# Conditioned transformer layer: retention, gated output, and 64-expert routed mixture

A Trainium2 kernel in raw Bass, and a series of changes to it. Each change is traced through the code, then its result is given.

The kernel drives TensorE, VectorE, ScalarE, gpsimd and sync as separate queues, ordered by semaphores that count tiles, steps and DMA increments. After the trunk and the routing, each of the 64 experts takes up to 64 token rows: gpsimd gathers them from `h2_rows`, TensorE, ScalarE and VectorE compute them, and gpsimd scatter-adds the result into `y_rows[0]` or `y_rows[1]`. An expert with more rows runs further blocks, numbered `u` across all experts, which use the single buffers `xg_f`, `xT_f`, `hid_f`, `hidT_f` and `yb_f` and add into `y_rows[2]`. The gather of the next further block is prefetched, and `f_scattered` counts 16 for the zero fill of `y_rows[2]` and 16 for each further scatter-add. At the end gpsimd loads the three `y_rows` tensors into `hTf`, `Fm` and `VG`.

## The inputs

The reference program's inputs, by name, type and shape:

~~~text
x_prompt: float32 [1, 128, 1024]
x_sample: float32 [1, 256, 1024]
state_ret_fwd: float32 [1, 1, 4, 128, 128]
state_ret_bwd: float32 [1, 1, 4, 128, 128]
c: float32 [1, 1024]
c_ctx: float32 [1024]
w_ada: float32 [1, 1024, 6144]
b_ada: float32 [1, 6144]
norm1_g: float32 [1, 1024]
norm2_g: float32 [1, 1024]
w_in: float32 [1, 1024, 5120]
ret_decay_fwd: float32 [1, 4]
ret_decay_bwd: float32 [1, 4]
ret_gn_g: float32 [1, 512]
w_four_out: float32 [1, 1024, 1024]
w_ret_out: float32 [1, 512, 1024]
w_out: float32 [1, 1024, 1024]
w_router: float32 [1, 1024, 64]
router_bias: float32 [1, 64]
w_exp_gate: float32 [1, 64, 1024, 256]
w_exp_up: float32 [1, 64, 1024, 256]
w_exp_down: float32 [1, 64, 256, 1024]
w_shared_gate: float32 [1, 1024, 256]
w_shared_up: float32 [1, 1024, 256]
w_shared_down: float32 [1, 256, 1024]
final_norm_g: float32 [1024]
~~~

## The kernel

This version passes the check below. Parts that the changes do not touch are left out, as marked.

~~~python
import numpy as np
import concourse.bass as bass
from concourse import mybir
from concourse.alu_op_type import AluOpType as ALU
from contextlib import ExitStack
F32 = mybir.dt.float32
BF16 = mybir.dt.bfloat16
I32 = mybir.dt.int32
ACT = mybir.ActivationFunctionType
AX = mybir.AxisListType
P = 128
D = 1024
KC = D // P
CTX, LAT = 128, 256
T = CTX + LAT
TT = T // P
H = 4
RW = H * P
G = 8
E = 64
EG = 8
TOPG = 4
ED = 256
SLOTS = 64
EPS = 1e-6
ROUTED_SCALE = 2.5
GRID_W = 64
ROPE_BASE = 10000.0
ROWS = 2 * T + P
BIG = 3.0e38
CELL = 2048
PIECE = 2 * CELL
NPIECE_SLOTS = 6
NSLOT = 4
EXPERT = 3 * CELL
FURTHER = 64
BANKS = 8
def constants():
# ... lines 39 to 60 left out
    parts["slot"] = np.tile(a(1, SLOTS + 1)[None], (P, 1))
    nr = T // SLOTS
    parts["tie"] = np.tile((a(EG)[None] < a(EG)[:, None]).astype(float).reshape(1, -1), (P, 1))
    parts["over"] = np.tile((SLOTS * a(1, nr))[None], (P, 1))
# ... lines 65 to 74 left out
def distances():
    delta = np.arange(3 * P)[None] - P - np.arange(P)[:, None]
    return np.concatenate([np.maximum(delta, 0), np.maximum(-delta, 0)], 1).astype(np.float32)
CONST_AT = constants()[1]
NCONST = max(b for _, b in CONST_AT.values())
PIECES = (["ada2", "ada3", "ada0", "ada1"] + [f"win{i}" for i in range(6)]
          + ["win6", "four0", "win7", "four1", "win8", "win9", "ret", "ada4", "ada5", "out0", "out1",
             "ada8", "ada9", "ada6", "ada7", "ada10", "ada11", "sgu", "sd"])
PIECE_AT = {name: n for n, name in enumerate(PIECES)}
def psum_tiles():
    out = []
    def mod(name):
        out.extend((f"{name}{j}", "V") for j in range(2))
        out.extend((f"{name}_row{c}{j}", "V" if name.startswith("sc") else "A") for c in range(2) for j in range(2))
# ... lines 89 to 126 left out
TILES = psum_tiles()
TILE_AT = {name: n for n, (name, _) in enumerate(TILES)}
TURN = {}
for _n, (_name, _eng) in enumerate(TILES):
    TURN[_name] = sum(e == _eng for _, e in TILES[:_n + 1])
LAST_READ = {f"ada{i}": f"{name}{i % 2}" for name, i0 in (("sh1", 0), ("sc1", 2), ("g1", 4), ("sh2", 6), ("sc2", 8), ("g2", 10))
# ... lines 133 to 136 left out
QUAD = 16
def trunk_kernel(nc, A, outs, consts, dists):
    y_prompt, y_sample, new_f, new_b = outs
    ctx = ExitStack()
    with ctx:
        def sb(name, shape, dt=F32):
            return ctx.enter_context(nc.sbuf_tensor(name, shape, dt))
        ring = sb("ring", [P, NSLOT * EXPERT])
        C = sb("consts_sb", [P, NCONST])
        x = sb("x", [P, TT, D])
        hT = sb("hT", [P, KC, T])
        U = sb("U", [P, 3072])
        Fm = sb("Fm", [P, 3072])
        VG = sb("VG", [P, 3072])
        QK = sb("QK", [P, 3072])
        DT = sb("DT", [P, H, 3 * P])
        MB = sb("MB", [P, 1024])
        S0 = sb("S0", [P, 2, H, P])
        AB = sb("AB", [P, 2, 768])
        work = sb("work", [P, 1024])
        small = sb("small", [P, 256])
        cond = sb("cond", [P, 2, KC])
        condr = sb("condr", [P, KC, 32])
        cbf = sb("cbf", [P, 2, P], BF16)
        idx = sb("idx", [P, E + FURTHER], I32)
        cw = sb("cw", [P, E + FURTHER])
        gather_rows = sb("gather_rows", [P, NSLOT], I32)
        scatter_rows = sb("scatter_rows", [P, NSLOT], I32)
        rows_further = sb("rows_further", [P, 2], I32)
        tab = sb("tab", [1, 2 * E + 2], I32)
        ps = [ctx.enter_context(nc.psum_tensor(f"bank{i}", [P, 512], F32)) for i in range(BANKS)]
        h2_rows = nc.dram_tensor("h2_rows", [ROWS, 512], F32, kind="Internal").ap()
        y_rows = [nc.dram_tensor(f"y_rows{n}", [ROWS, 512], F32, kind="Internal").ap() for n in range(3)]
        sems = {}
        def sem(name):
            if name not in sems:
                sems[name] = ctx.enter_context(nc.semaphore(name))
            return sems[name]
        def const(name, rows=P):
            a, b = CONST_AT[name]
            return C[0:rows, a:b]
        ident = const("ident")
        cols = const("cols")
        uT = U[:, :].rearrange("p (g t) -> p g t", g=G)
        q_nat = U[:, 0:1536].rearrange("p (t n) -> p t n", t=TT)
# ... lines 182 to 198 left out
        hst = small[:, 136:184].rearrange("p (n c) -> p n c", c=4)
        AB1 = AB[:, :, :].rearrange("p a b -> p (a b)")
        def rows_of(buf, at):
            return buf[:, at:at + 2048].rearrange("p (c n) -> p c n", c=2)
# ... lines 203 to 211 left out
        SECTION = {
            "sc1": (2, QK[:, 0:1024], QK[0:2, 1024:2048], QK[:, 2048:3072], rows_of(Fm, 0)),
            "sh1": (0, U[:, 0:1024], U[0:2, 1024:2048], None, rows_of(VG, 0)),
            "g1": (4, AB1[:, 0:1024], VG[0:2, 2048:3072], None, rows_of(VG, 0)),
            "sc2": (8, AB1[:, 0:1024], QK[0:2, 2048:3072], Fm[:, 2048:3072], rows_of(Fm, 0)),
            "sh2": (6, U[:, 2048:3072], DTf[0:2, 0:1024], None, rows_of(QK, 0)),
            "g2": (10, S0f[:, :], AB1[0:2, 0:1024], None, rows_of(U, 0)),
        }
        HN = {1: [Fm[:, 2048:3072], VG[:, 2048:3072], U[:, 2048:3072]],
              2: [VG[:, 0:1024], VG[:, 1024:2048], VG[:, 2048:3072]]}
        onehot = Fm[:, :].bitcast(BF16).rearrange("p (b c e s) -> p b c e s", b=2, c=TT, e=QUAD)
        hTf = hT[:, :, :].rearrange("p k t -> p (k t)")
        xg = [QK[:, 0:512], QK[:, 512:1024], hTf[:, 0:512], hTf[:, 512:1024]]
# ... lines 225 to 241 left out
        R = DTf.rearrange("p (n c e) -> p n c e", n=8, c=TT)
# ... lines 243 to 268 left out
        def piece(name):
            s = PIECE_AT[name] % NPIECE_SLOTS
            return ring[:, s * PIECE:(s + 1) * PIECE]
        def piece_landed(eng, name, parts=1):
            n = PIECE_AT[name]
            eng.wait_ge(sem(f"piece_slot{n % NPIECE_SLOTS}"), LANDED[name])
# ... lines 275 to 278 left out
        def expert(s):
            w = ring[:, s * EXPERT:(s + 1) * EXPERT]
            return (w[:, 0:CELL].rearrange("p (k f) -> p k f", k=KC),
                    w[:, CELL:2 * CELL].rearrange("p (k f) -> p k f", k=KC),
                    w[:, 2 * CELL:3 * CELL].rearrange("p (j d) -> p j d", j=2))
        def emptied(eng, name):
            eng.wait_ge(sem(f"emptied_{TILES[TILE_AT[name]][1]}"), TURN[name])
        def computed(eng, name):
            eng.wait_ge(sem("tile_done"), TILE_AT[name] + 1)
        for name in ("tile_done", "emptied_A", "emptied_V"):
            sem(name)
        block = ctx.enter_context(nc.Block())
        def stand_alone(eng, signal):
            eng.sem_inc(sem(signal), 1)
        def column(table, b):
            return table[:, b:b + 1] if isinstance(b, int) else table[:, bass.ds(b, 1)]
        def many(eng):
            eng.wait_ge(sem("table_ready"), 1)
            return eng.value_load(tab[0:1, 2 * E:2 * E + 1], min_val=0, max_val=1)
        def further_blocks(eng, e, block):
            n = eng.value_load(column(tab[0:1, :], e), min_val=0, max_val=T // SLOTS - 1)
            with eng.If(n > 0):
                first = eng.value_load(column(tab[0:1, :], e + E), min_val=0, max_val=FURTHER - T // SLOTS)
                with eng.Fori(0, n) as i:
                    block(first + i)
        def load_expert(sp, row, s):
            w = ring[:, s * EXPERT:(s + 1) * EXPERT]
            src = (lambda a: a[row:row + P, :]) if isinstance(row, int) else (lambda a: a[bass.ds(row, P), :])
            sp.dma_start(w[:, 0:CELL], src(w_eg)).then_inc(sem(f"gate_up_slot{s}"), 16)
            sp.dma_start(w[:, CELL:2 * CELL], src(w_eu)).then_inc(sem(f"gate_up_slot{s}"), 16)
            sp.dma_start(w[:, 2 * CELL:3 * CELL], src(w_ed)).then_inc(sem(f"down_slot{s}"), 16)
        @block.sync
        def _(sp):
# ... lines 312 to 345 left out
            for t in range(TT):
                sp.wait_ge(sem("out_ready"), t + 1)
                dst = y_prompt[0, :, :] if t == 0 else y_sample[0, (t - 1) * P:t * P, :]
                sp.dma_start(dst, x[:, t, :]).then_inc(sem("out_written"), 16)
            sp.wait_ge(sem("out_written"), 16 * TT)
        def gather(pool, b, s):
            nc.gpsimd.tensor_copy(gather_rows[:, s:s + 1], column(idx, b)).then_inc(sem("gather_rows_ready"), 1)
            pool.wait_ge(sem("gather_rows_ready"), b + 1)
            stand_alone(pool, "pool_passed")
            pool.indirect_dma_start(xg[s], None, h2_rows, bass.IndirectOffsetOnAxis(gather_rows[:, s:s + 1], 0),
                                    bounds_check=ROWS - 1).then_inc(sem(f"gathered{s}"), 16)
        def scatter_add(pool, b, s):
            nc.gpsimd.tensor_copy(scatter_rows[:, s:s + 1], column(idx, b)).then_inc(sem("scatter_rows_ready"), 1)
            pool.wait_ge(sem("scatter_rows_ready"), b + 1)
            pool.wait_ge(sem("y_ready"), b + 1)
            if not (isinstance(b, int) and b < 2):
                pool.wait_ge(sem(f"scattered{s % 2}"), (b - s % 2) * 8)
            stand_alone(pool, "pool_passed")
            pool.indirect_dma_start(y_rows[s % 2], bass.IndirectOffsetOnAxis(scatter_rows[:, s:s + 1], 0), yb[s], None,
                                    bounds_check=ROWS - 1, compute_op=ALU.add).then_inc(sem(f"scattered{s % 2}"), 16)
        @block.gpsimd
        def _(pool):
            pool.dma_start(C[:, :], consts).then_inc(sem("consts_in"), 16)
            pool.dma_start(cond[:, 0, :], A["c_ctx"].rearrange("(p k) -> p k", p=P)).then_inc(sem("cond_in"), 16)
            pool.dma_start(cond[:, 1, :], A["c"].rearrange("o (p k) -> (o p) k", p=P)).then_inc(sem("cond_in"), 16)
            def bias_rows(name):
                i, _, bias, gain, _ = SECTION[name]
                pool.dma_start(bias, b_ada[0:1, i * 512:i * 512 + D].broadcast_to([2, D])).then_inc(sem(f"{name}_bias_in"), 16)
                if gain is not None:
                    g = A["norm1_g"] if name == "sc1" else A["norm2_g"]
                    pool.dma_start(gain, g[0:1, :].broadcast_to([P, D])).then_inc(sem(f"{name}_bias_in"), 16)
            bias_rows("sc1")
            bias_rows("sh1")
            pool.dma_start(x[:, 0, :], A["x_prompt"][0, :, :]).then_inc(sem("x_in"), 16)
            pool.dma_start(x[:, 1:3, :], A["x_sample"][0, :, :].rearrange("(t p) d -> p t d", p=P)).then_inc(sem("x_in"), 16)
            pool.dma_start(dist, dists).then_inc(sem("dist_in"), 16)
            pool.dma_start(dec[:, 0:4], A["ret_decay_fwd"][0:1, :].broadcast_to([P, H])).then_inc(sem("decay_in"), 16)
            pool.dma_start(dec[:, 4:8], A["ret_decay_bwd"][0:1, :].broadcast_to([P, H])).then_inc(sem("decay_in"), 16)
            pool.dma_start(S0[:, 0, :, :], A["state_ret_fwd"][0, 0].rearrange("h d e -> d h e")).then_inc(sem("state_in"), 16)
            pool.dma_start(S0[:, 1, :, :], A["state_ret_bwd"][0, 0].rearrange("h d e -> d h e")).then_inc(sem("state_in"), 16)
            pool.dma_start(gn_col, A["ret_gn_g"].rearrange("o (h p) -> (o p) h", p=P), allow_slow_non_contiguous=True).then_inc(sem("gn_in"), 16)
            pool.dma_start(bias_row[:, :], A["router_bias"][0:1, :].broadcast_to([P, E])).then_inc(sem("router_in"), 16)
            nc.gpsimd.memset(AB1[:, 0:512], 0.0).then_inc(sem("zeros"), 1)
            pool.wait_ge(sem("zeros"), 1)
            pool.dma_start(h2_rows[2 * T:ROWS, :], AB1[:, 0:512]).then_inc(sem("pads_written"), 16)
            for n in range(3):
                pool.dma_start(y_rows[n].rearrange("(n p) c -> p n c", p=P),
                               AB1[:, 0:512].unsqueeze(1).broadcast_to([P, ROWS // P, 512])).then_inc(sem("pads_written" if n < 2 else "f_scattered"), 16)
            pool.wait_ge(sem("pads_written"), 48)
            pool.wait_ge(sem("f_scattered"), 16)
            emptied(pool, "state1")
            pool.dma_start(new_f[0, 0].rearrange("h d e -> d h e"), state_sb[:, 0, :, :]).then_inc(sem("states_written"), 16)
            pool.dma_start(new_b[0, 0].rearrange("h d e -> d h e"), state_sb[:, 1, :, :]).then_inc(sem("states_written"), 16)
            pool.wait_ge(sem("states_written"), 32)
            computed(pool, "retT2")
            bias_rows("g1")
            computed(pool, "ro7")
            pool.dma_start(wr, A["w_router"].rearrange("o (p k) e -> (o p) k e", p=P)).then_inc(sem("router_in"), 16)
            bias_rows("sc2")
            bias_rows("sh2")
            computed(pool, "sc2_row11")
            bias_rows("g2")
            for t in range(TT):
                pool.wait_ge(sem("h2_ready"), t + 1)
                pool.dma_start(h2_rows[2 * t * P:2 * (t + 1) * P, :].rearrange("(p j) n -> p (j n)", j=2),
                               HN[2][t]).then_inc(sem("h2_written"), 16)
            for t in range(TT):
                emptied(pool, f"sd{t}1")
                pool.dma_start(y_rows[0][2 * t * P:2 * (t + 1) * P, :].rearrange("(p j) n -> p (j n)", j=2),
                               ysh).then_inc(sem("y_started"), 16)
                pool.wait_ge(sem("y_started"), 16 * (t + 1))
            pool.dma_start(fin_g, A["final_norm_g"].rearrange("(o n) -> o n", o=1).broadcast_to([P, D])).then_inc(sem("fin_in"), 16)
            pool.wait_ge(sem("h2_written"), 16 * TT)
            pool.wait_ge(sem("index_ready"), 5)
            emptied(pool, "sd21")
            for b in range(NSLOT):
                gather(pool, b, b)
            pool.wait_ge(sem("further_index_ready"), 1)
            pool.wait_ge(sem("table_ready"), 1)
            def gather_further(u):
                nc.gpsimd.tensor_copy(rows_further[:, 0:1], column(idx, u + E)).then_inc(sem("f_gather_ready"), 1)
                pool.wait_ge(sem("f_gather_ready"), u + 1)
                stand_alone(pool, "pool_passed")
                pool.indirect_dma_start(xg_f, None, h2_rows, bass.IndirectOffsetOnAxis(rows_further[:, 0:1], 0),
                                        bounds_check=ROWS - 1).then_inc(sem("f_gathered"), 16)
            def further(e):
                def block(u):
                    pool.wait_ge(sem("f_tokens_used"), u + 1)
                    stand_alone(pool, "pool_passed")
                    gather_further(u + 1)
                    pool.wait_ge(sem("f_scattered"), u * 16 + 16)
                    stand_alone(pool, "pool_passed")
                    nc.gpsimd.tensor_copy(rows_further[:, 1:2], column(idx, u + E)).then_inc(sem("rows_further_ready"), 1)
                    pool.wait_ge(sem("rows_further_ready"), u + 1)
                    pool.wait_ge(sem("f_y_ready"), u + 1)
                    stand_alone(pool, "pool_passed")
                    pool.indirect_dma_start(y_rows[2], bass.IndirectOffsetOnAxis(rows_further[:, 1:2], 0), yb_f, None,
                                            bounds_check=ROWS - 1, compute_op=ALU.add).then_inc(sem("f_scattered"), 16)
                further_blocks(pool, e, block)
            def step(b, s):
                if not (isinstance(b, int) and b + NSLOT >= E):
                    pool.wait_ge(sem("tokens_used"), b + 1)
                    stand_alone(pool, "pool_passed")
                    gather(pool, b + NSLOT, s)
                if not (isinstance(b, int) and b + 1 >= E):
                    further(b + 1)
                scatter_add(pool, b, s)
            gather_further(0)
            further(0)
            for b in range(NSLOT):
                step(b, b)
            with pool.Fori(1, E // NSLOT - 1) as i:
                for s in range(NSLOT):
                    step(i * NSLOT + s, s)
            for b in range(E - NSLOT, E):
                step(b, b % NSLOT)
            for n in range(2):
                pool.wait_ge(sem(f"scattered{n}"), 8 * E)
            total = pool.value_load(tab[0:1, 2 * E + 1:2 * E + 2], min_val=0, max_val=FURTHER - T // SLOTS)
            pool.wait_ge(sem("f_gathered"), total * 16 + 16)
            pool.wait_ge(sem("f_scattered"), total * 16 + 16)
            stand_alone(pool, "pool_passed")
            for t in range(TT):
                for n, dst in enumerate((hTf, Fm, VG)):
                    pool.dma_start(dst[:, t * D:(t + 1) * D],
                                   y_rows[n][2 * t * P:2 * (t + 1) * P, :].rearrange("(p j) n -> p (j n)", j=2)).then_inc(sem(f"y_in{t}"), 16)
        @block.tensor
        def _(pe):
            mm = nc.tensor.matmul
            turn = [0]
            def bank(name):
                n = TILE_AT[name]
                assert n == turn[0], (name, TILES[turn[0]])
                turn[0] += 1
                if n >= BANKS:
                    before, eng = TILES[n - BANKS]
                    pe.wait_ge(sem(f"emptied_{eng}"), TURN[before])
                return ps[n % BANKS]
            def done(ins):
                ins.then_inc(sem("tile_done"), 1)
            def section(name):
# ... lines 487 to 496 left out
                for c in range(2):
                    for j in range(2):
                        o = bank(f"{name}_row{c}{j}")
                        done(mm(o[:, :], cols[:, 9 + c:10 + c].broadcast_to([P, P]), row[:, j * 512:(j + 1) * 512], start=True, stop=True))
            pe.wait_ge(sem("consts_in"), 16)
            pe.wait_ge(sem("cond_ready"), 2)
# ... lines 503 to 516 left out
            def features(tile, w, m, rhs, kc):
                o = bank(tile)
                for k in range(kc):
                    ins = mm(o[:, 0:T], w[:, k, m * P:(m + 1) * P], rhs[:, k, :], start=(k == 0), stop=(k == kc - 1))
                done(ins)
# ... lines 522 to 723 left out
            with pe.If(more > 0):
                for q in range(1, FURTHER // QUAD):
                    index_products(o, E // QUAD + q, M6X, q * QUAD).then_inc(sem("more_index"), 1)
                pe.wait_ge(sem("more_index_out"), 1)
            pe.nop()
            def tokens(b, s, turn):
                par = s % 2
                pe.wait_ge(sem(f"gathered{s}"), turn)
                if not (isinstance(b, int) and b < 2):
                    pe.wait_ge(sem("xT_ready"), b - 1)
                for k in range(4):
                    ins = nc.tensor.transpose(ps[4 + par][:, k * P:(k + 1) * P], xg[s][:, k * P:(k + 1) * P], ident)
                ins.then_inc(sem("tokens_used"), 1)
# ... lines 737 to 748 left out
            def hidden_T(b, par):
                pe.wait_ge(sem("hid_ready"), b + 1)
                if not (isinstance(b, int) and b < 2):
                    pe.wait_ge(sem("hidT_ready"), b - 1)
                stand_alone(pe, "pe_passed")
                for j in range(2):
                    ins = nc.tensor.transpose(ps[6 + par][:, j * SLOTS:(j + 1) * SLOTS], hid[par][SLOTS:P, j:ED:2], ident[SLOTS:P, SLOTS:P])
                ins.then_inc(sem("hidT_done"), 1)
# ... lines 757 to 767 left out
            def further(e, i, s):
                par = s % 2
                wg, wu, wd = expert(s)
                def block(u):
                    pe.wait_ge(sem("f_gathered"), u * 16 + 16)
                    pe.wait_ge(sem("xT_ready"), e + 1)
                    for k in range(4):
                        ins = nc.tensor.transpose(ps[4 + par][:, k * P:(k + 1) * P], xg_f[:, k * P:(k + 1) * P], ident)
                    ins.then_inc(sem("f_tokens_used"), 1)
                    pe.wait_ge(sem("f_xT_ready"), u + 1)
                    pe.wait_ge(sem(f"gate_up_slot{s}"), i * 32 + 32)
                    pe.wait_ge(sem(f"down_slot{s}"), i * 16 + 16)
                    if not (isinstance(e, int) and e < 2):
                        pe.wait_ge(sem("y_ready"), e - 1)
                    stand_alone(pe, "pe_passed")
                    for k in range(KC):
                        lhs = xT_f[:, k % 4, (k // 4) * SLOTS:(k // 4 + 1) * SLOTS]
                        mm(ps[par][0:SLOTS, 0:ED], lhs, wg[:, k, :], start=(k == 0), stop=(k == KC - 1))
                        ins = mm(ps[par][SLOTS:P, 0:ED], lhs, wu[:, k, :], start=(k == 0), stop=(k == KC - 1))
                    ins.then_inc(sem("f_gate_up_done"), 1)
                    pe.wait_ge(sem("f_hid_ready"), u + 1)
                    stand_alone(pe, "pe_passed")
                    for j in range(2):
                        ins = nc.tensor.transpose(ps[6 + par][:, j * SLOTS:(j + 1) * SLOTS], hid_f[SLOTS:P, j:ED:2], ident[SLOTS:P, SLOTS:P])
                    ins.then_inc(sem("f_hidT_done"), 1)
                    pe.wait_ge(sem("f_hidT_ready"), u + 1)
                    for j in range(2):
                        mm(ps[2 + par][0:SLOTS, :], hidT_f[:, j, :], wd[:, j, 0:512], start=(j == 0), stop=(j == 1))
                        ins = mm(ps[2 + par][SLOTS:P, :], hidT_f[:, j, :], wd[:, j, 512:1024], start=(j == 0), stop=(j == 1))
                    ins.then_inc(sem("f_down_done"), 1)
                further_blocks(pe, e, block)
            def step(b, i, s, more):
                further(b, i, s)
                gate_up(b, s, i * 32 + 32)
                if more:
                    tokens(b + 1, (s + 1) % NSLOT, i * 16 + (32 if s == NSLOT - 1 else 16))
                if not (isinstance(b, int) and b == 0):
                    down(b - 1, (s - 1) % NSLOT, i * 16 + (16 if s else 0))
                hidden_T(b, s % 2)
# ... lines 807 to 816 left out
        def _(act):
            chain = [0]
            turns = [0]
            def link(ins):
                chain[0] += 1
                ins.then_inc(sem("act_chain"), 1)
                act.wait_ge(sem("act_chain"), chain[0])
            def tile(name):
                act.wait_ge(sem("tile_done"), TILE_AT[name] + 1)
                return ps[TILE_AT[name] % BANKS]
            def emptied_by(ins, name):
                assert TURN[name] == turns[0] + 1, name
                turns[0] += 1
                ins.then_inc(sem("emptied_A"), 1)
            def spread(name):
                rows = SECTION[name][4]
                for c in range(2):
                    for j in range(2):
                        n = f"{name}_row{c}{j}"
                        o = tile(n)
                        emptied_by(nc.scalar.copy(rows[:, c, j * 512:(j + 1) * 512], o[:, :]), n)
            act.wait_ge(sem("cond_in"), 32)
            for c in range(2):
                nc.scalar.activation(condr[:, :, c::2], cond[:, c, :].unsqueeze(2).broadcast_to([P, KC, 16]), ACT.Silu).then_inc(sem("cond_ready"), 1)
            act.wait_ge(sem("x_in"), 32)
            for t in range(TT):
# ... lines 843 to 855 left out
            def hT_half(n):
                for t in range(TT):
                    name = f"h{n}T{t}0"
                    o = tile(name)
                    emptied_by(nc.scalar.copy(hT[:, 0:4, t * P:(t + 1) * P], o[:, :].rearrange("p (k t) -> p k t", k=4)), name)
# ... lines 861 to 884 left out
            for kind in ("gf", "gr"):
                for m in range(KC):
                    n = m + (KC if kind == "gr" else 0)
                    if n >= 2:
                        emptied(act, f"{'fo' if n - 2 < KC else 'ro'}{(n - 2) % KC}")
                    o = tile(f"{kind}{m}")
                    emptied_by(nc.scalar.activation(tmpg[:, m % 2, :], o[:, 0:T], ACT.Sigmoid), f"{kind}{m}")
# ... lines 892 to 924 left out
            o = tile("further")
            emptied_by(nc.scalar.copy(further_sb[:, 0:QUAD, :], o[:, 0:QUAD * 6].rearrange("p (e n) -> p e n", n=6)), "further")
            act.wait_ge(sem("index_ready"), 5)
            act.wait_ge(sem("further_index_ready"), 1)
            act.wait_ge(sem("table_ready"), 1)
            def silu(b, par):
                act.wait_ge(sem("gate_up_done"), b + 1)
                if not (isinstance(b, int) and b < 2):
                    act.wait_ge(sem("hid_ready"), b - 1)
                nc.scalar.activation(sg[par][SLOTS:P, :], ps[par][0:SLOTS, 0:ED], ACT.Silu).then_inc(sem("silu_ready"), 1)
            def outputs(b, s):
                act.wait_ge(sem("down_done"), b + 1)
                if not (isinstance(b, int) and b < NSLOT):
                    act.wait_ge(sem(f"scattered{s % 2}"), (b - s % 2) * 8 - 16)
                nc.scalar.activation(yb[s], ps[2 + s % 2][:, :], ACT.Copy, scale=column(cw, b)).then_inc(sem("y_ready"), 1)
            def further(e, par):
                def block(u):
                    act.wait_ge(sem("f_gate_up_done"), u + 1)
                    nc.scalar.activation(sg_f[SLOTS:P, :], ps[par][0:SLOTS, 0:ED], ACT.Silu).then_inc(sem("f_silu_ready"), 1)
                    act.wait_ge(sem("f_down_done"), u + 1)
                    act.wait_ge(sem("f_scattered"), u * 16 + 16)
                    nc.scalar.activation(yb_f, ps[2 + par][:, :], ACT.Copy, scale=column(cw, u + E)).then_inc(sem("f_y_ready"), 1)
                further_blocks(act, e, block)
            def step(b, s):
                further(b, s % 2)
                silu(b, s % 2)
                if not (isinstance(b, int) and b == 0):
                    outputs(b - 1, (s - 1) % NSLOT)
            for b in range(2 * NSLOT):
                step(b, b % NSLOT)
            with act.Fori(2, E // NSLOT) as i:
                for s in range(NSLOT):
                    step(i * NSLOT + s, s)
            outputs(E - 1, (E - 1) % NSLOT)
            for t in range(TT):
                act.wait_ge(sem("x2_ready"), t + 1)
# ... lines 961 to 964 left out
        def _(dve):
# ... lines 966 to 968 left out
            def link(ins):
                chain[0] += 1
                ins.then_inc(sem("vec_chain"), 1)
                dve.wait_ge(sem("vec_chain"), chain[0])
            def tile(name):
                dve.wait_ge(sem("tile_done"), TILE_AT[name] + 1)
                return ps[TILE_AT[name] % BANKS]
            def emptied_by(ins, name):
                assert TURN[name] == turns[0] + 1, name
                turns[0] += 1
                ins.then_inc(sem("emptied_V"), 1)
            def section(name):
                _, row, bias, gain, rows = SECTION[name]
                for j in range(2):
# ... lines 983 to 986 left out
                    if j == 0:
                        dve.wait_ge(sem(f"{name}_bias_in"), 16 if gain is None else 32)
                    v.tensor_tensor(row[0:2, cut], row[0:2, cut], bias[:, cut], ALU.add).then_inc(sem(f"{name}_row"), 1)
                if gain is not None:
# ... lines 991 to 1017 left out
            for c in range(6):
                d = 0 if c in (0, 1, 4) else H
                ins = v.tensor_scalar(pw[:, c, :], lg[:, d:d + H], cols[:, c:c + 1], None, ALU.mult)
                if c < 5:
# ... lines 1022 to 1029 left out
            def modulate(n, scale, shift):
                dve.wait_ge(sem("emptied_V"), TURN[f"{scale}_row11"])
                rs, rh = SECTION[scale][4], SECTION[shift][4]
                for t in range(TT):
                    c = 0 if t == 0 else 1
                    link(v.scalar_tensor_tensor(work[:, :], x[:, t, :], rstd[:, t:t + 1], rs[:, c, :], ALU.mult, ALU.mult))
                    v.tensor_tensor(HN[n][t].rearrange("p (k q) -> p k q", k=KC), work[:, :].rearrange("p (q k) -> p k q", k=KC),
                                    rh[:, c, :].rearrange("p (q k) -> p k q", k=KC), ALU.add).then_inc(sem(f"h{n}_ready"), 1)
                    dve.wait_ge(sem(f"h{n}_ready"), t + 1)
            def hT_half(n):
                for t in range(TT):
                    name = f"h{n}T{t}1"
                    o = tile(name)
                    ins = v.tensor_copy(hT[:, 4:8, t * P:(t + 1) * P], o[:, :].rearrange("p (k t) -> p k t", k=4))
                    emptied_by(ins, name)
            section("sc1")
            section("sh1")
            dve.wait_ge(sem("emptied_A"), TURN["sh1_row11"])
            modulate(1, "sc1", "sh1")
            hT_half(1)
            dve.wait_ge(sem("f_scattered"), 16)
            dve.wait_ge(sem("pads_written"), 48)
            for g in range(G):
                a = AB[:, g % 2, :]
                if g >= 2:
                    dve.wait_ge(sem("tile_done"), TILE_AT[f"pos{g - 2}"] + 1)
                o = tile(f"chan{g}a")
                emptied_by(v.tensor_copy(a[:, 0:512], o[:, :]), f"chan{g}a")
                o = tile(f"chan{g}b")
                emptied_by(v.tensor_copy(a[:, 512:768], o[:, 0:256]), f"chan{g}b")
            for name, nat in (("q", q_nat), ("k", k_nat)):
                for t in range(TT):
                    o = tile(f"{name}{t}")
                    if t == 0:
                        emptied_by(v.tensor_copy(nat[:, 0, :], o[:, :]), f"{name}{t}")
                        continue
                    cos = const("rope_cos")[:, (t - 1) * P:t * P]
                    sin = const("rope_sin")[:, (t - 1) * P:t * P]
                    cosb = cos.unsqueeze(1).broadcast_to([P, H, P])
                    sin4 = sin.rearrange("p (a b f) -> p a b f", a=2, b=2)
                    src = o[:, :].rearrange("p (h a b f) -> p h a b f", h=H, a=2, b=2)
                    dst = work[:, 0:512].rearrange("p (h a b f) -> p h a b f", h=H, a=2, b=2)
                    for s in range(2):
                        link(v.tensor_tensor(dst[:, :, :, s, :], src[:, :, :, 1 - s, :],
                                             sin4[:, :, s, :].unsqueeze(1).broadcast_to([P, H, 2, 32]), ALU.mult))
                    ins = v.tensor_tensor(work[:, 512:1024].rearrange("p (h n) -> p h n", h=H), o[:, :].rearrange("p (h n) -> p h n", h=H), cosb, ALU.mult)
                    emptied_by(ins, f"{name}{t}")
# ... lines 1077 to 1083 left out
            for d in range(2):
                v.tensor_tensor(kw[:, d, :].rearrange("p (h n) -> p h n", h=H), k_nat[:, 0, :].rearrange("p (h n) -> p h n", h=H),
                                pw[:, 4 + d, :].unsqueeze(2).broadcast_to([P, H, P]), ALU.mult).then_inc(sem("kw_ready"), 1)
            dve.wait_ge(sem("kw_ready"), 2)
            o = tile("sc_ctx")
# ... lines 1089 to 1094 left out
            hn = lambda a: a.rearrange("p (h n) -> p h n", h=H)
            spread4 = lambda a: a.unsqueeze(2).broadcast_to([P, H, P])
            for t in range(TT):
                ow, sq = work[:, 0:512], work[:, 512:1024]
# ... lines 1099 to 1204 left out
            link(v.reciprocal(rg[:, 732:735], ws))
            v.scalar_tensor_tensor(r_w, r_w, ROUTED_SCALE, rg[:, 732:735].unsqueeze(2).broadcast_to([P, TT, E]), ALU.mult, ALU.mult).then_inc(sem("w_ready"), 1)
            dve.wait_ge(sem("w_ready"), 1)
            def brings(table, weights, done):
                v.tensor_copy(table[:, :, :, 1], cols[:, 8:9].unsqueeze(1).broadcast_to([P, TT, E]))
                v.memset(table[:, :, :, 2], 1.0)
                for t in range(TT):
                    v.memset(table[:, t, :, 0], float(P * (t - TT)))
                link(v.tensor_copy(table[:, :, :, 3], weights))
                link(v.tensor_tensor(r_x, weights, table[:, :, :, 3], ALU.subtract))
                link(v.tensor_copy(table[:, :, :, 4], r_x))
                link(v.tensor_tensor(r_x, r_x, table[:, :, :, 4], ALU.subtract))
                v.tensor_copy(table[:, :, :, 5], r_x).then_inc(sem(done), 1)
                dve.wait_ge(sem(done), 1)
# ... lines 1219 to 1226 left out
            dve.wait_ge(sem("rank_ready"), 1)
            emptied_by(v.memset(minus_slots, -float(SLOTS)), "rank")
            cnt = rg[0:E, 256:257]
            o = tile("count")
# ... lines 1231 to 1235 left out
            def onehots(q, ranks, at):
                if q >= 2:
                    dve.wait_ge(sem("onehot_used"), q - 1)
                for t in range(TT):
                    ins = v.tensor_tensor(onehot[:, q % 2, t, :, :],
                                          ranks[:, t, at:at + QUAD].unsqueeze(2).broadcast_to([P, QUAD, SLOTS]),
                                          const("slot").unsqueeze(1).broadcast_to([P, QUAD, SLOTS]), ALU.is_equal)
                ins.then_inc(sem("onehot_ready"), 1)
            onehots(0, r_rank, 0)
            o = tile("start")
            emptied_by(v.tensor_copy(before_n, o[0:E, 0:1]), "start")
            dve.wait_ge(sem("emptied_V"), turns[0])
            v.scalar_tensor_tensor(end_n, before_n, 1.0, further_n, ALU.add, ALU.add).then_inc(sem("start_ready"), 1)
            slots = const("slot", E)
            v.tensor_scalar(since, slots, -1.0, before_n, ALU.add, ALU.is_ge).then_inc(sem("mine_ready"), 1)
            dve.wait_ge(sem("start_ready"), 1)
            dve.wait_ge(sem("mine_ready"), 1)
            v.scalar_tensor_tensor(mine, slots, end_n, since, ALU.is_lt, ALU.mult).then_inc(sem("mine_ready"), 1)
            dve.wait_ge(sem("mine_ready"), 2)
            v.scalar_tensor_tensor(rounds, slots, before_n, mine, ALU.subtract, ALU.mult).then_inc(sem("mine_ready"), 1)
            onehots(1, r_rank, QUAD)
            o = tile("table")
            link(v.tensor_copy(tab[0:1, 0:2 * E], o[0:1, 0:2 * E]))
            emptied_by(v.tensor_tensor(total, o[0:1, E - 1:E], tab[0:1, 2 * E - 1:2 * E], ALU.add), "table")
            dve.wait_ge(sem("emptied_V"), turns[0])
            link(v.tensor_copy(tab[0:1, 2 * E + 1:2 * E + 2], total))
            v.tensor_scalar(tab[0:1, 2 * E:2 * E + 1], total, float(QUAD), None, ALU.is_ge).then_inc(sem("table_ready"), 1)
            o = tile("rank_x")
            emptied_by(v.tensor_copy(rank_x, o[:, 0:TT * FURTHER].rearrange("p (t e) -> p t e", t=TT)), "rank_x")
            o = tile("w_x")
            emptied_by(v.tensor_copy(w_x, o[:, 0:TT * FURTHER].rearrange("p (t e) -> p t e", t=TT)), "w_x")
            for q in range(2, E // QUAD):
                onehots(q, r_rank, q * QUAD)
            dve.wait_ge(sem("emptied_V"), turns[0])
            brings(M6X, w_x, "m6x_ready")
            onehots(E // QUAD, rank_x, 0)
            def rows_and_weights(src, at, n, done):
                a, b = work[:, 512:512 + n], work[:, 640:640 + n]
                v.tensor_tensor(a, src[:, :, 0], src[:, :, 1], ALU.add).then_inc(sem(done), 1)
                v.tensor_scalar(b, src[:, :, 2], cols[:, 7:8], cols[:, 6:7], ALU.mult, ALU.add).then_inc(sem(done), 1)
                dve.wait_ge(sem(done), 2)
                v.scalar_tensor_tensor(idx[:, at:at + n], a, 2.0, b, ALU.mult, ALU.add).then_inc(sem(done), 1)
                dve.wait_ge(sem(done), 3)
                v.tensor_tensor(a, src[:, :, 3], src[:, :, 4], ALU.add).then_inc(sem(done), 1)
# ... lines 1280 to 1284 left out
            dve.wait_ge(sem("emptied_A"), TURN["further"])
            rows_and_weights(further_sb[:, 0:QUAD, :], E, QUAD, "further_first_ready")
            more = many(dve)
            with dve.If(more > 0):
                for q in range(1, FURTHER // QUAD):
                    if q > 1:
                        dve.wait_ge(sem("more_index"), q - 1)
                    for t in range(TT):
                        ins = v.tensor_tensor(onehot[:, q % 2, t, :, :],
                                              rank_x[:, t, q * QUAD:(q + 1) * QUAD].unsqueeze(2).broadcast_to([P, QUAD, SLOTS]),
                                              const("slot").unsqueeze(1).broadcast_to([P, QUAD, SLOTS]), ALU.is_equal)
                    ins.then_inc(sem("onehot_ready"), 1)
                dve.wait_ge(sem("more_index"), FURTHER // QUAD - 1)
                v.tensor_copy(further_sb[:, QUAD:, :], ps[TILE_AT["further"] % BANKS][:, QUAD * 6:FURTHER * 6].rearrange("p (e n) -> p e n", n=6)).then_inc(sem("more_index_out"), 1)
                dve.wait_ge(sem("more_index_out"), 1)
                rows_and_weights(further_sb[:, QUAD:, :], E + QUAD, FURTHER - QUAD, "further_rest_ready")
            v.memset(work[:, 0:1], 0.0).then_inc(sem("further_index_ready"), 1)
            def tokens(b, par):
                dve.wait_ge(sem("tokens_used"), b + 1)
                if not (isinstance(b, int) and b < 2):
                    dve.wait_ge(sem("gate_up_done"), b - 1)
                v.tensor_copy(xT[par], ps[4 + par][:, :].rearrange("p (k s) -> p k s", k=4)).then_inc(sem("xT_ready"), 1)
            def hidden(b, par):
                dve.wait_ge(sem("silu_ready"), b + 1)
                if not (isinstance(b, int) and b < 2):
                    dve.wait_ge(sem("hidT_done"), b - 1)
                v.tensor_tensor(hid[par][SLOTS:P, :], sg[par][SLOTS:P, :], ps[par][SLOTS:P, 0:ED], ALU.mult).then_inc(sem("hid_ready"), 1)
            def hidden_T(b, par):
                dve.wait_ge(sem("hidT_done"), b + 1)
                if not (isinstance(b, int) and b < 2):
                    dve.wait_ge(sem("down_done"), b - 1)
                v.tensor_copy(hidT[par], ps[6 + par][:, 0:2 * SLOTS].rearrange("p (j s) -> p j s", j=2)).then_inc(sem("hidT_ready"), 1)
            def further(e, par):
                def block(u):
                    dve.wait_ge(sem("f_tokens_used"), u + 1)
                    v.tensor_copy(xT_f, ps[4 + par][:, :].rearrange("p (k s) -> p k s", k=4)).then_inc(sem("f_xT_ready"), 1)
                    dve.wait_ge(sem("f_silu_ready"), u + 1)
                    v.tensor_tensor(hid_f[SLOTS:P, :], sg_f[SLOTS:P, :], ps[par][SLOTS:P, 0:ED], ALU.mult).then_inc(sem("f_hid_ready"), 1)
                    dve.wait_ge(sem("f_hidT_done"), u + 1)
                    v.tensor_copy(hidT_f, ps[6 + par][:, 0:2 * SLOTS].rearrange("p (j s) -> p j s", j=2)).then_inc(sem("f_hidT_ready"), 1)
                further_blocks(dve, e, block)
            def step(b, s, more):
                further(b, s % 2)
                if more:
                    tokens(b + 1, (s + 1) % 2)
                hidden(b, s % 2)
                hidden_T(b, s % 2)
# ... lines 1332 to 1354 left out
_INS = ["x_prompt", "x_sample", "state_ret_fwd", "state_ret_bwd", "c", "c_ctx", "w_ada", "b_ada", "norm1_g", "norm2_g",
# ... lines 1356 to 1358 left out
_OUTS = [(1, CTX, D), (1, LAT, D), (1, 1, H, P, P), (1, 1, H, P, P)]
def kernel(**inputs):
# ... lines 1361 to 1364 left out
    for name in _INS:
        a = np.ascontiguousarray(inputs[name])
        arrays[f"in_{name}"] = a
        args[name] = nc.dram_tensor(f"in_{name}", a.shape, mybir.dt.from_np(a.dtype), kind="ExternalInput").ap()
    table = constants()[0]
    arrays["in_consts"] = table
    consts = nc.dram_tensor("in_consts", table.shape, F32, kind="ExternalInput").ap()
    arrays["in_dists"] = distances()
    dists = nc.dram_tensor("in_dists", (P, 6 * P), F32, kind="ExternalInput").ap()
    outs = [nc.dram_tensor(f"out_{i}", shape, F32, kind="ExternalOutput").ap() for i, shape in enumerate(_OUTS)]
# ... lines 1375 to 1378 left out
~~~

## The check

Each version is built for the chip and then run in the instruction-level simulator with its race detector on. The run must end, and the outputs must be finite and agree with the reference within bounds. A version can fail by a data race (a PSUM bank conflict among them), a semaphore race, a deadlock, NaN or inf, wrong values, a read of memory that it has not written, or a refusal by the build. The simulator fills memory that was never written with NaN and refuses most reads of bytes that still belong to an earlier tile.

## Change 1, to the kernel above

~~~diff
--- before.py
+++ after.py
@@ -461,10 +461,6 @@
                 step(b, b % NSLOT)
             for n in range(2):
                 pool.wait_ge(sem(f"scattered{n}"), 8 * E)
-            total = pool.value_load(tab[0:1, 2 * E + 1:2 * E + 2], min_val=0, max_val=FURTHER - T // SLOTS)
-            pool.wait_ge(sem("f_gathered"), total * 16 + 16)
-            pool.wait_ge(sem("f_scattered"), total * 16 + 16)
-            stand_alone(pool, "pool_passed")
             for t in range(TT):
                 for n, dst in enumerate((hTf, Fm, VG)):
                     pool.dma_start(dst[:, t * D:(t + 1) * D],
~~~

The change deletes, at the end of the gpsimd queue, the load of `total`, the waits on `f_gathered` and `f_scattered`, and the `stand_alone` after them. Two things are to be checked: whether every scatter-add into `y_rows[2]` has landed before its rows are read into `VG`, and whether the last gather into `xg_f` is ordered before any later write to the bytes it fills.

In `step`, `further(b + 1)` comes ahead of `scatter_add(b, s)`. The last call, `further(63)`, is made in the step of expert 62, so the scatter-adds of experts 62 and 63 are issued on the gpsimd queue behind every further block. They raise `scattered0` and `scattered1`, and the loop that remains waits for `8 * E` = 512 on each, which is all 32 scatter-adds of 16. The Trainium skill's page "DMA: Bandwidth & Descriptors" states that a DMA generated by gpsimd gets one increment from each of the 16 engines, and that an increment lands only after every earlier write of its engine. At 512 every scatter-add into `y_rows[2]` has therefore landed before the load into `VG`.

`gather_further(0)` is issued before `further(0)`, and each later gather is issued inside a block as `gather_further(u + 1)`. The last gather thus also precedes the scatter-adds of 62 and 63 on the same engines, so its writes into `xg_f` have landed at 512. The DMAs into `hTf`, `Fm` and `VG` stand behind both waits.

Verdict: it passes the check.

Result: the version passed the check.

## Change 2, on top of change 1

~~~diff
--- before.py
+++ after.py
@@ -162,8 +162,8 @@
         cw = sb("cw", [P, E + FURTHER])
         gather_rows = sb("gather_rows", [P, NSLOT], I32)
         scatter_rows = sb("scatter_rows", [P, NSLOT], I32)
-        rows_further = sb("rows_further", [P, 2], I32)
-        tab = sb("tab", [1, 2 * E + 2], I32)
+        rows_further = sb("rows_further", [P, 1], I32)
+        tab = sb("tab", [1, 2 * E + 1], I32)
         ps = [ctx.enter_context(nc.psum_tensor(f"bank{i}", [P, 512], F32)) for i in range(BANKS)]
         h2_rows = nc.dram_tensor("h2_rows", [ROWS, 512], F32, kind="Internal").ap()
         y_rows = [nc.dram_tensor(f"y_rows{n}", [ROWS, 512], F32, kind="Internal").ap() for n in range(3)]
@@ -390,9 +390,8 @@
             pool.dma_start(h2_rows[2 * T:ROWS, :], AB1[:, 0:512]).then_inc(sem("pads_written"), 16)
             for n in range(3):
                 pool.dma_start(y_rows[n].rearrange("(n p) c -> p n c", p=P),
-                               AB1[:, 0:512].unsqueeze(1).broadcast_to([P, ROWS // P, 512])).then_inc(sem("pads_written" if n < 2 else "f_scattered"), 16)
-            pool.wait_ge(sem("pads_written"), 48)
-            pool.wait_ge(sem("f_scattered"), 16)
+                               AB1[:, 0:512].unsqueeze(1).broadcast_to([P, ROWS // P, 512])).then_inc(sem("pads_written"), 16)
+            pool.wait_ge(sem("pads_written"), 64)
             emptied(pool, "state1")
             pool.dma_start(new_f[0, 0].rearrange("h d e -> d h e"), state_sb[:, 0, :, :]).then_inc(sem("states_written"), 16)
             pool.dma_start(new_b[0, 0].rearrange("h d e -> d h e"), state_sb[:, 1, :, :]).then_inc(sem("states_written"), 16)
@@ -422,25 +421,19 @@
                 gather(pool, b, b)
             pool.wait_ge(sem("further_index_ready"), 1)
             pool.wait_ge(sem("table_ready"), 1)
-            def gather_further(u):
-                nc.gpsimd.tensor_copy(rows_further[:, 0:1], column(idx, u + E)).then_inc(sem("f_gather_ready"), 1)
-                pool.wait_ge(sem("f_gather_ready"), u + 1)
-                stand_alone(pool, "pool_passed")
-                pool.indirect_dma_start(xg_f, None, h2_rows, bass.IndirectOffsetOnAxis(rows_further[:, 0:1], 0),
-                                        bounds_check=ROWS - 1).then_inc(sem("f_gathered"), 16)
             def further(e):
                 def block(u):
-                    pool.wait_ge(sem("f_tokens_used"), u + 1)
+                    nc.gpsimd.tensor_copy(rows_further[:, :], column(idx, u + E)).then_inc(sem("rows_further_ready"), 1)
+                    pool.wait_ge(sem("rows_further_ready"), u + 1)
                     stand_alone(pool, "pool_passed")
-                    gather_further(u + 1)
+                    pool.indirect_dma_start(xg_f, None, h2_rows, bass.IndirectOffsetOnAxis(rows_further[:, :], 0),
+                                            bounds_check=ROWS - 1).then_inc(sem("f_gathered"), 16)
+                    pool.wait_ge(sem("f_y_ready"), u + 1)
+                    stand_alone(pool, "pool_passed")
+                    pool.indirect_dma_start(y_rows[2], bass.IndirectOffsetOnAxis(rows_further[:, :], 0), yb_f, None,
+                                            bounds_check=ROWS - 1, compute_op=ALU.add).then_inc(sem("f_scattered"), 16)
                     pool.wait_ge(sem("f_scattered"), u * 16 + 16)
                     stand_alone(pool, "pool_passed")
-                    nc.gpsimd.tensor_copy(rows_further[:, 1:2], column(idx, u + E)).then_inc(sem("rows_further_ready"), 1)
-                    pool.wait_ge(sem("rows_further_ready"), u + 1)
-                    pool.wait_ge(sem("f_y_ready"), u + 1)
-                    stand_alone(pool, "pool_passed")
-                    pool.indirect_dma_start(y_rows[2], bass.IndirectOffsetOnAxis(rows_further[:, 1:2], 0), yb_f, None,
-                                            bounds_check=ROWS - 1, compute_op=ALU.add).then_inc(sem("f_scattered"), 16)
                 further_blocks(pool, e, block)
             def step(b, s):
                 if not (isinstance(b, int) and b + NSLOT >= E):
@@ -450,7 +443,6 @@
                 if not (isinstance(b, int) and b + 1 >= E):
                     further(b + 1)
                 scatter_add(pool, b, s)
-            gather_further(0)
             further(0)
             for b in range(NSLOT):
                 step(b, b)
@@ -938,7 +930,6 @@
                     act.wait_ge(sem("f_gate_up_done"), u + 1)
                     nc.scalar.activation(sg_f[SLOTS:P, :], ps[par][0:SLOTS, 0:ED], ACT.Silu).then_inc(sem("f_silu_ready"), 1)
                     act.wait_ge(sem("f_down_done"), u + 1)
-                    act.wait_ge(sem("f_scattered"), u * 16 + 16)
                     nc.scalar.activation(yb_f, ps[2 + par][:, :], ACT.Copy, scale=column(cw, u + E)).then_inc(sem("f_y_ready"), 1)
                 further_blocks(act, e, block)
             def step(b, s):
@@ -1043,8 +1034,7 @@
             dve.wait_ge(sem("emptied_A"), TURN["sh1_row11"])
             modulate(1, "sc1", "sh1")
             hT_half(1)
-            dve.wait_ge(sem("f_scattered"), 16)
-            dve.wait_ge(sem("pads_written"), 48)
+            dve.wait_ge(sem("pads_written"), 64)
             for g in range(G):
                 a = AB[:, g % 2, :]
                 if g >= 2:
@@ -1254,8 +1244,7 @@
             link(v.tensor_copy(tab[0:1, 0:2 * E], o[0:1, 0:2 * E]))
             emptied_by(v.tensor_tensor(total, o[0:1, E - 1:E], tab[0:1, 2 * E - 1:2 * E], ALU.add), "table")
             dve.wait_ge(sem("emptied_V"), turns[0])
-            link(v.tensor_copy(tab[0:1, 2 * E + 1:2 * E + 2], total))
-            v.tensor_scalar(tab[0:1, 2 * E:2 * E + 1], total, float(QUAD), None, ALU.is_ge).then_inc(sem("table_ready"), 1)
+            v.tensor_scalar(tab[0:1, 2 * E:2 * E + 1], total, float(QUAD), None, ALU.is_gt).then_inc(sem("table_ready"), 1)
             o = tile("rank_x")
             emptied_by(v.tensor_copy(rank_x, o[:, 0:TT * FURTHER].rearrange("p (t e) -> p t e", t=TT)), "rank_x")
             o = tile("w_x")
~~~

The change gathers each further block inside its own `block`, without prefetch, counts the `y_rows[2]` fill on `pads_written`, drops the ScalarE wait on `f_scattered`, and tests `total` with `is_gt`. Two things are to be checked: whether each scatter-add from `yb_f` has landed before `yb_f` is rewritten or `y_rows[2]` read back, and whether every `idx` column that `further` reads has been written.

The four fills now count on `pads_written`, 16 for `h2_rows` and 48 for `y_rows`, and gpsimd waits for 64, so `f_scattered` starts at 0. Block `u` issues one scatter-add and then waits for `u * 16 + 16`, which includes its own 16. Only behind that wait does block u + 1 rewrite `rows_further` and issue its gather. TensorE waits for that gather on `f_gathered`, and ScalarE writes `yb_f` only after `f_down_done`, at the end of that TensorE chain. Scatter-add u has therefore landed before `yb_f` is rewritten. The loads of `y_rows[2]` stand behind the last block's wait on the gpsimd queue.

Blocks run from 0 to total - 1, and `column(idx, u + E)` reads column 64 + u. The call with `E, QUAD` always fills columns 64 to 79. With a total of 16 the highest column read is 79. With 17 or more, `is_gt` gives 1 and the second call fills 80 to 127. Gpsimd waits for `further_index_ready`, which is raised behind both calls.

Verdict: it passes the check.

Result: the version passed the check.

## Change 3, to the kernel above

~~~diff
--- before.py
+++ after.py
@@ -1258,8 +1258,7 @@
             link(v.tensor_copy(tab[0:1, 0:2 * E], o[0:1, 0:2 * E]))
             emptied_by(v.tensor_tensor(total, o[0:1, E - 1:E], tab[0:1, 2 * E - 1:2 * E], ALU.add), "table")
             dve.wait_ge(sem("emptied_V"), turns[0])
-            link(v.tensor_copy(tab[0:1, 2 * E + 1:2 * E + 2], total))
-            v.tensor_scalar(tab[0:1, 2 * E:2 * E + 1], total, float(QUAD), None, ALU.is_ge).then_inc(sem("table_ready"), 1)
+            v.tensor_scalar(tab[0:1, 2 * E:2 * E + 1], total, float(QUAD), None, ALU.is_gt).then_inc(sem("table_ready"), 1)
             o = tile("rank_x")
             emptied_by(v.tensor_copy(rank_x, o[:, 0:TT * FURTHER].rearrange("p (t e) -> p t e", t=TT)), "rank_x")
             o = tile("w_x")
~~~

The change removes the copy of `total` into the last column of `tab` and sets the `more` flag by `is_gt` against `QUAD` in place of `is_ge`. Two things are to be checked: whether the `tab` column that gpsimd loads for its final waits has been written, and whether every `idx` column that `gather_further` reads has been written when `total` equals `QUAD`.

`tab` has `2 * E + 2` = 130 columns. The copy from the `"table"` tile fills columns 0 to 127, and the `tensor_scalar` fills column 128 with the flag. Column 129 was filled by `link(v.tensor_copy(tab[0:1, 2 * E + 1:2 * E + 2], total))`, which the diff deletes. Gpsimd still runs `total = pool.value_load(tab[0:1, 2 * E + 1:2 * E + 2], ...)` after its waits on `scattered0` and `scattered1`. Waiting for `table_ready` does not help, because that signal now stands behind the writes of columns 0 to 128 alone. The load reads bytes of `tab` that were never written, and the last counts for `f_gathered` and `f_scattered` would be built from them.

Block `u` prefetches with `gather_further(u + 1)`, so `idx` is read up to column 64 + total. Columns 64 to 79 are always filled, and 80 to 127 only under the flag. With a total of exactly 16, `is_gt` gives 0 while column 80 is read, which is a second fault. With any other total the `idx` reads stay within filled columns. The load from `tab` is made whatever the total is, so that read of unwritten memory breaks the run.

Verdict: it reads memory that it has not written, or goes out of bounds.

Result: the version read memory that it had not written, or went out of bounds.

~~~text
RuntimeError: Attempt to read data for sbuf tensor tab (id: 28) accessed memory that's uninitialized
~~~
